# A change to a kernel

A Trainium2 kernel in raw Bass. Each change is traced through the code before it is run; then its result is given, and at the end why.

## The inputs

From the reference program:

~~~python
D_MODEL = 1024
BATCH = 1
SEQ = 2048
DEPTH = 1
DEC_BATCH = 8
DEC_SEQ = 8
PAST_LEN = 4096
PAGE_SIZE = 128
D_CONV = D_MODEL // 2
CONV_WIDTH = 3
N_HEADS = 8
HEAD_DIM = 64
N_KV_HEADS = 2
GROUP = N_HEADS // N_KV_HEADS
D_ATT = N_HEADS * HEAD_DIM
D_KV = N_KV_HEADS * HEAD_DIM
N_IDX_HEADS = 8
IDX_DIM = 64
TOPK_MAX = 256
Q_BLOCK = 128
EPS = 1e-6
NEG = -1e30
IN_SIZES = (D_CONV, D_CONV, D_CONV, D_CONV, D_ATT, D_KV, D_KV, D_ATT,
            N_IDX_HEADS * IDX_DIM, IDX_DIM, N_IDX_HEADS, D_MODEL, D_MODEL)
D_IN = sum(IN_SIZES)
kernel_name = "hybrid_conv_dsa_gated_decode_step"
_drawn_inputs = setup_inputs
def setup_inputs(seed: int = 0) -> dict:
    key = jax.random.key(seed)
    ks = jax.random.split(key, 16)
    n_pages = PAST_LEN // PAGE_SIZE
    used = DEC_BATCH * n_pages
    n_phys = used + max(1, used // 4)
    f = jnp.float32
    x_prompt = jax.random.normal(ks[0], (BATCH, SEQ, D_MODEL), f)
    x_sample = jax.random.normal(ks[1], (DEC_BATCH, DEC_SEQ, D_MODEL), f)
    cache_k = jax.random.normal(ks[2], (DEPTH, n_phys, PAGE_SIZE, N_KV_HEADS, HEAD_DIM), f)
    cache_v = jax.random.normal(ks[3], (DEPTH, n_phys, PAGE_SIZE, N_KV_HEADS, HEAD_DIM), f)
    cache_kidx = jax.random.normal(ks[4], (DEPTH, n_phys, PAGE_SIZE, IDX_DIM), f)
    state_conv = jax.random.normal(ks[5], (DEPTH, DEC_BATCH, CONV_WIDTH - 1, D_CONV), f)
    page_table = jax.random.permutation(ks[6], n_phys)[:used].reshape(DEC_BATCH, n_pages).astype(jnp.int32)
    norm_gain = 1.0 + 0.1 * jax.random.normal(ks[7], (DEPTH, D_MODEL), f)
    w_in = jax.random.normal(ks[8], (DEPTH, D_MODEL, D_IN), f) * D_MODEL ** -0.5
    conv_w = jax.random.normal(ks[9], (DEPTH, CONV_WIDTH, D_CONV), f) * CONV_WIDTH ** -0.5
    w_up_conv = jax.random.normal(ks[10], (DEPTH, D_CONV, D_MODEL), f) * D_CONV ** -0.5
    w_up_attn = jax.random.normal(ks[11], (DEPTH, D_ATT, D_MODEL), f) * D_ATT ** -0.5
    w_out = jax.random.normal(ks[12], (DEPTH, D_MODEL, D_MODEL), f) * D_MODEL ** -0.5
    final_gain = 1.0 + 0.1 * jax.random.normal(ks[13], (D_MODEL,), f)
    return {"x_prompt": x_prompt, "x_sample": x_sample, "cache_k": cache_k, "cache_v": cache_v,
            "cache_kidx": cache_kidx, "state_conv": state_conv, "page_table": page_table,
            "norm_gain": norm_gain, "w_in": w_in, "conv_w": conv_w, "w_up_conv": w_up_conv,
            "w_up_attn": w_up_attn, "w_out": w_out, "final_gain": final_gain}
def setup_inputs(seed=0):
    import zlib
    import numpy as np
    out = dict(_drawn_inputs(seed))
    spreads = {}
    factors = {}
    for name, (base, spread) in spreads.items():
        noise = np.random.default_rng([zlib.crc32(name.encode()), seed]).standard_normal(out[name].shape)
        drawn = base * np.exp(spread * noise) if base else spread * noise
        out[name] = __import__('jax').numpy.asarray(drawn.astype(out[name].dtype))
    for name, factor in factors.items():
        out[name] = (out[name] * factor).astype(out[name].dtype)
    return out
~~~

## The kernel

This version passes the check below. Parts that the changes do not touch are left out, as marked.

~~~python
from contextlib import ExitStack, contextmanager
import concourse.bass as bass
from concourse import mybir
F32 = mybir.dt.float32
I32 = mybir.dt.int32
ALU = mybir.AluOpType
ACT = mybir.ActivationFunctionType
AX_X = mybir.AxisListType.X
D = 1024
S = 2048
DB, DT = 8, 8
ST = DB * DT
DC = 512
NH, HD, NKV = 8, 64, 2
G = NH // NKV
NI, ID = 8, 64
PAGE, NPAGE = 128, 32
PAST = PAGE * NPAGE
TOPK = 256
EPS = 1e-6
P = 128
KC = D // P
NT = S // P
BAND = 512
NBAND = S // BAND
TPB = BAND // P
# ... lines 27 to 30 left out
ISCALE = float(NI) ** -0.5
# ... lines 32 to 34 left out
KVW = 2 * NKV * HD
IKW = ID + NI
class Named:
    pass
class Chain:
    def __init__(self, eng, sem):
        self.eng, self.sem, self.n = eng, sem, 0
    def done(self, ins):
        ins.then_inc(self.sem, 1)
        self.n += 1
        self.eng.wait_ge(self.sem, self.n)
class Stage:
    def __init__(self, nc, ctx, name):
        self.nc, self.ctx, self.name, self.sems = nc, ctx, name, []
    def sb(self, name, shape, dt=F32):
        return self.ctx.enter_context(self.nc.sbuf_tensor(f"{self.name}_{name}", shape, dt))
    def psum(self, name, shape):
        return self.ctx.enter_context(self.nc.psum_tensor(f"{self.name}_{name}", shape, F32))
    def sem(self, name):
        self.sems.append(self.ctx.enter_context(self.nc.semaphore(f"{self.name}_{name}")))
        return self.sems[-1]
# ... lines 56 to 62 left out
def refined_rstd(nc, v, ms, tmp, rstd, std):
    v.done(nc.vector.reciprocal(rstd, std))
    v.done(nc.vector.tensor_tensor(tmp, rstd, rstd, ALU.mult))
    v.done(nc.vector.tensor_tensor(tmp, tmp, ms, ALU.mult))
    v.done(nc.vector.tensor_scalar(tmp, tmp, -0.5, 1.5, ALU.mult, ALU.add))
    v.done(nc.vector.tensor_tensor(rstd, rstd, tmp, ALU.mult))
def stage_constants(nc, c):
    with ExitStack() as ctx:
        m = Stage(nc, ctx, "const")
        iotas, cleared, made = m.sem("iotas"), m.sem("cleared"), m.sem("made")
        keys = m.sb("keys", [P, S], I32)
        with m.round() as block:
            @block.gpsimd
            def _(pool):
                nc.gpsimd.memset(c.ident[:], 0.0).then_inc(cleared, 1)
                nc.gpsimd.iota(keys[:], [[1, S]], base=0, channel_multiplier=-1).then_inc(iotas, 1)
                pool.wait_ge(cleared, 1)
                nc.gpsimd.affine_select(out=c.ident[:], in_=c.ident[:], compare_op=ALU.not_equal, fill=1.0,
                                        base=0, pattern=[[-1, P]], channel_multiplier=1).then_inc(made, 1)
            @block.vector
            def _(dve):
                dve.wait_ge(iotas, 1)
                nc.vector.tensor_copy(c.keypos[:], keys[:]).then_inc(made, 1)
# ... lines 86 to 110 stand in the diff
        k_out = a["new_k_prompt"].rearrange("l b (t p) h d -> (l b t) p (h d)", p=P)
        v_out = a["new_v_prompt"].rearrange("l b (t p) h d -> (l b t) p (h d)", p=P)
        i_out = a["new_kidx_prompt"].rearrange("l b (t p) d -> (l b t) p d", p=P)
        with m.round() as block:
            @block.sync
            def _(sp):
                sp.dma_start(gain[:], a["norm_gain"][0:1, :].to_broadcast([P, D])).then_inc(weights, 16)
                sp.dma_start(wkv[:], win[:, :, O_K:O_K + KVW]).then_inc(weights, 16)
# ... lines 119 to 132 stand in the diff
                        sp.wait_ge(evacuated, t + 1)
                        _, ko, vo, io = dram(t)
# ... lines 135 to 242 stand in the diff
                    a["new_kidx_sample"].rearrange("l b t d -> (l b t) d"))
        tiles(1, ST, sample_dram, lambda t: (c.xsT[:], c.ksT[:], c.iksT[:], c.vs[:], c.iws[:]))
# ... lines 245 to 252 stand in the diff
        m = Stage(nc, ctx, "attn")
        qT = m.sb("qT", [P, 2, 2, 4, BAND])
        q_idx = m.sb("q_idx", [P, NI, P])
        q_att = m.sb("q_att", [P, NH, P])
        work = m.sb("work", [P, 2 * S])
        acc = work[:, 0:S]
        relu = work[:, S:2 * S].rearrange("p (n k) -> p n k", k=512)
        bias_h = relu
        prob = m.sb("prob", [P, 2, S])
        bias = m.sb("bias", [P, S])
        w_q = [x.rearrange("p (k n) -> p k n", k=KC) for x in (work[:], prob[:].rearrange("p s k -> p (s k)"))]
        probT = m.sb("probT", [P, 2, 4, P])
        later = m.sb("later", [P, P])
        att = m.sb("att", [P, NH * HD])
        attT = m.sb("attT", [P, 4, P])
        w_rest = m.sb("w_rest", [P, 2, KC, P])
        rest = m.sb("rest", [P, 3, 512])
        best = m.sb("best", [P, 8])
# ... lines 271 to 274 left out
        ps_s = m.psum("ps_s", [P, 4, 512])
        ps_p = m.psum("ps_p", [P, 2, 4, P])
        ps_o = m.psum("ps_o", [P, NH * HD])
        ps_r = m.psum("ps_r", [P, 512])
        (loaded, projected, kept, q_staged, next_staged, scored, rectified, summed, scaled,
         multiplied, biased, maxed, exped, turned, turned_kept, weighted, normalised, att_turned,
         att_kept, stored, rest_done, rest_kept, own) = [m.sem(n) for n in (
            "loaded", "projected", "kept", "q_staged", "next_staged", "scored", "rectified", "summed",
            "scaled", "multiplied", "biased", "maxed", "exped", "turned", "turned_kept",
            "weighted", "normalised", "att_turned", "att_kept", "stored", "rest_done", "rest_kept", "own")]
        w_in = [m.sem(f"w_in{s}") for s in range(2)]
        rest_stored = [m.sem(f"rest_stored{s}") for s in range(3)]
# ... lines 287 to 290 left out
        def project():
            with m.round() as block:
                @block.sync
                def _(sp):
                    for j, col in enumerate((O_IQ, O_Q)):
                        sp.dma_start(w_q[j], win[:, :, col:col + NH * HD]).then_inc(w_in[j], 16)
                    sp.wait_ge(kept, 1)
                    for g in (R_C, R_U):
                        sp.dma_start(rest_out[g].rearrange("n p t -> p n t")[:, :, 0:LEAD],
                                     zeros[:].rearrange("p (n t) -> p n t", t=LEAD)
                                     ).then_inc(stored, 16)
                    sp.wait_ge(stored, 32)
                    for j in range(2):
                        sp.wait_ge(w_in[j], 16)
                @block.tensor
                def _(pe):
                    for g in range(8):
                        if g % 4 == 0:
                            pe.wait_ge(w_in[g // 4], 16)
                        if g >= 4:
                            pe.wait_ge(projected, g - 3)
                        for k in range(KC):
                            last = nc.tensor.matmul(ps_s[:, g % 4, :], w_q[g // 4][:, k, (g % 4) * P:(g % 4 + 1) * P],
                                                    c.xnT[:, k, 0:BAND], start=(k == 0), stop=(k == KC - 1))
                        last.then_inc(loaded, 1)
                @block.scalar
                def _(act):
                    for g in range(8):
                        act.wait_ge(loaded, g + 1)
                        nc.scalar.activation(qT[:, 0, g // 4, g % 4, :], ps_s[:, g % 4, :], ACT.Copy,
                                             scale=1.0 if g < 4 else QSCALE).then_inc(projected, 1)
                @block.vector
                def _(dve):
                    v = Chain(dve, own)
                    nc.vector.memset(zeros[:], 0.0).then_inc(kept, 1)
                    nc.vector.memset(q_idx[:], 0.0)
                    nc.vector.memset(q_att[:], 0.0)
                    v.done(nc.vector.tensor_scalar(later[:], c.keypos[:, 0:P], 0.0, MASKED, ALU.is_gt, ALU.mult))
        def key_chunks(tokens):
            return [(k, min(512, tokens - k)) for k in range(0, tokens, 512)]
        def tile(T):
            b, i = divmod(T, TPB)
            fresh = T < NT
# ... lines 334 to 339 left out
            ahead = [O_IQ + i * P, O_Q + i * P] if b + 1 < NBAND else []
            done = sum(REST_LOADS[:T])
            quarters = [divmod(q, 4) for q in range(done, done + REST_LOADS[T])]
            loads = ahead + [GROUPS[g] + n * P for g, n in quarters]
# ... lines 344 to 350 left out
            with m.round() as block:
                @block.sync
                def _(sp):
                    def load(j):
                        sp.dma_start(w_rest[:, j % 2], win[:, :, loads[j]:loads[j] + P]
                                     ).then_inc(w_in[j % 2], 16)
                    for j in range(min(2, len(loads))):
                        load(j)
# ... lines 359 to 374 left out
                def _(act):
# ... lines 376 to 389 left out
                    def keep_rest(n):
                        for step in slot(n):
# ... lines 392 to 397 left out
                            if r is None:
                                nc.scalar.activation(qT[:, (b + 1) % 2, j, i, :], ps_r[:], ACT.Copy, scale=QSCALE if j else 1.0).then_inc(rest_kept, 1)
# ... lines 400 to 409 left out
                    for h in range(NH):
# ... lines 411 to 416 left out
                        for ch in range(before):
                            j = h * before + ch
                            act.wait_ge(turned, j + 1)
# ... lines 420 to 428 left out
                    if fresh:
                        if before:
                            act.wait_ge(multiplied, N)
                        for hh in range(2):
                            for kv in range(NKV):
                                nc.scalar.activation(q_att[kv * 64:kv * 64 + 64, kv * G + hh:kv * G + G:2, :],
                                                     qT[hh * 64:hh * 64 + 64, b % 2, 1, 2 * kv:2 * kv + 2,
                                                        i * P:(i + 1) * P], ACT.Copy).then_inc(next_staged, 1)
                    if T + 1 < NT:
                        nb, ni = divmod(T + 1, TPB)
                        act.wait_ge(rest_kept, len(items))
                        for hh in range(2):
                            half = slice(hh * 64, hh * 64 + 64)
                            nc.scalar.activation(q_idx[half, hh::2, :], qT[half, nb % 2, 0, :, ni * P:(ni + 1) * P],
                                                 ACT.Copy).then_inc(q_staged, 1)
                    if before:
                        act.wait_ge(att_turned, 1)
                        nc.scalar.activation(attT[:], ps_p[:, 0], ACT.Copy).then_inc(att_kept, 1)
                @block.vector
                def _(dve):
# ... lines 449 to 466 left out
                    def bias_head(h):
                        if h >= 2:
                            dve.wait_ge(turned, (h - 1) * before)
# ... lines 470 to 479 left out
                        nc.vector.tensor_scalar(negmax[:, h:h + 1], negmax[:, h:h + 1], -1.0, None,
                                                ALU.mult).then_inc(maxed, 1)
# ... lines 482 to 500 left out
                    if before:
# ... lines 502 to 504 left out
                        nc.vector.tensor_tensor(att[:].rearrange("p (h d) -> p h d", d=HD),
                                                ps_o[:].rearrange("p (h d) -> p h d", d=HD),
                                                rowsum[:].unsqueeze(2).to_broadcast([P, NH, HD]),
                                                ALU.mult).then_inc(normalised, 1)
                @block.tensor
                def _(pe):
# ... lines 511 to 537 left out
                    def transpose(h, ch):
                        j = h * before + ch
                        if j >= 2:
                            pe.wait_ge(turned_kept, j - 1)
                        for u in range(att_keys[ch][1] // P):
                            last = nc.tensor.transpose(ps_p[:, j % 2, u, :],
                                                       prob[:, h % 2, ch * 512 + u * P:ch * 512 + (u + 1) * P],
                                                       c.ident[:])
                        last.then_inc(turned, 1)
                    def weigh(h, ch):
                        j = h * before + ch
                        kv = h // G
                        pe.wait_ge(turned_kept, j + 1)
                        for u in range(att_keys[ch][1] // P):
                            t = ch * 4 + u
                            last = nc.tensor.matmul(ps_o[:, h * HD:(h + 1) * HD], probT[:, j % 2, u, :],
                                                    c.v[:, t * P + kv * HD:t * P + (kv + 1) * HD],
                                                    start=(t == 0), stop=(t == T - 1))
                        last.then_inc(weighted, 1)
# ... lines 557 to 575 left out
                    if before:
                        pe.wait_ge(normalised, 1)
                        pe.wait_ge(turned_kept, N)
                        for n in range(4):
                            last = nc.tensor.transpose(ps_p[:, 0, n, :], att[:, n * P:(n + 1) * P], c.ident[:])
                        last.then_inc(att_turned, 1)
# ... lines 582 to 584 left out
KEYS = PAST + ST
# ... lines 586 to 591 left out
        k.rows = m.sb("rows", [P, DB], I32)
# ... lines 593 to 610 left out
def sample_scores(nc, c, a, o):
    (rows, table, ints, step8, low, same_t, same_b, later, newpos, slopes) = (
        o.rows, o.table, o.ints, o.step8, o.low, o.same_t, o.same_b, o.later, o.newpos, o.slopes)
    sel, spread, iq_bd, q_bd, iw_rows, bias = o.sel, o.spread, o.iq_bd, o.q_bd, o.iw_rows, o.bias
    with ExitStack() as ctx:
        m = Stage(nc, ctx, "sidx")
        kidx = m.sb("kidx", [P, DB, TPR * ID])
        with ExitStack() as inner:
# ... lines 619 to 622 left out
            (tabled, loaded, stored, spread_in, ready, rowed, gathered, projected, kept, own) = [w.sem(n) for n in (
                "tabled", "loaded", "stored", "spread_in", "ready", "rowed", "gathered", "projected", "kept", "own")]
            win = a["w_in"].rearrange("l (k p) n -> (l p) k n", p=P)
            with w.round() as block:
# ... lines 627 to 664 left out
                def _(pe):
                    pe.wait_ge(loaded, 32)
                    for g in range(8):
                        for k in range(KC):
                            last = nc.tensor.matmul(ps[:, g, :], wq[:, g // 4, k, (g % 4) * P:(g % 4 + 1) * P],
                                                    c.xsT[:, k, :], start=(k == 0), stop=(k == KC - 1))
                    last.then_inc(projected, 1)
                @block.scalar
                def _(act):
                    act.wait_ge(projected, 1)
                    nc.scalar.activation(qs[:, 0], ps[:, 0:4, :], ACT.Copy)
                    nc.scalar.activation(qs[:, 1], ps[:, 4:8, :], ACT.Copy, scale=QSCALE).then_inc(kept, 1)
                @block.vector
                def _(dve):
# ... lines 679 to 693 left out
                    for h in range(NH):
                        v.done(nc.vector.tensor_scalar(slopes[:, h, :], same_t[0:ST, :], SLOPES[h], None, ALU.mult))
                    for b in range(DB):
                        v.done(nc.vector.tensor_scalar(spread[:, b, :], slopes[:].rearrange("p h t -> p (h t)"),
                                                       same_b[0:ST, b:b + 1], None, ALU.mult))
# ... lines 699 to 701 left out
                    dve.wait_ge(kept, 1)
                    for par in range(2):
                        for hh in range(2):
                            dst = iq_bd[par * 64:par * 64 + 64, :, par * 64:par * 64 + 64]
                            v.done(nc.vector.tensor_copy(
                                dst.rearrange("d b (n i t) -> d i n b t", i=2, t=DT)[:, hh],
                                qs[hh * 64:hh * 64 + 64, 0].rearrange("d n (b t) -> d n b t", t=DT)))
                    for kv in range(NKV):
                        for hh in range(2):
                            dst = q_bd[kv * 64:kv * 64 + 64, :, kv * 32:kv * 32 + 32]
                            v.done(nc.vector.tensor_copy(
                                dst.rearrange("d b (n i t) -> d i n b t", i=2, t=DT)[:, hh],
                                qs[hh * 64:hh * 64 + 64, 1, 2 * kv:2 * kv + 2].rearrange("d n (b t) -> d n b t", t=DT)))
# ... lines 715 to 719 left out
        ps_t = m.psum("ps_t", [P, 2, 4, P])
        ps_i = m.psum("ps_i", [P, 2, 512])
        ps_s = m.psum("ps_s", [ST, 2, 2, 512])
        (turned, kept, scored, rectified, summed, read, positioned, own, rest_done, rest_kept) = [m.sem(n) for n in (
            "turned", "kept", "scored", "rectified", "summed", "read", "positioned", "own", "rest_done", "rest_kept")]
        w_loaded = [m.sem(f"w_loaded{s}") for s in range(2)]
        rest_stored = [m.sem(f"rest_stored{s}") for s in range(4)]
# ... lines 727 to 731 left out
        with m.round() as block:
            @block.tensor
            def _(pe):
                def turn(g):
                    ch, b = items[g]
                    if g >= 2:
                        pe.wait_ge(kept, g - 1)
                    for u in range(4):
                        t = (ch * 4 + u) * 2
                        last = nc.tensor.transpose(ps_t[:, g % 2, u, :], kidx[:, b, t * ID:(t + 2) * ID], c.ident[:])
                    last.then_inc(turned, 1)
                def score_of(g):
# ... lines 744 to 746 left out
                    if ch < 4:
                        pe.wait_ge(kept, g + 1)
# ... lines 749 to 753 left out
                def sum_heads(g):
# ... lines 755 to 758 left out
                    if ch < 4:
                        for par in range(2):
                            half = slice(par * 64, par * 64 + 64)
                            last = nc.tensor.matmul(ps_s[:, ch % 2, par, :], sel[half, b, :], relu[half, g % 2, :],
                                                    start=(b == 0), stop=(b == DB - 1))
                    else:
                        last = nc.tensor.matmul(ps_s[:, 0, 0, 0:ST], sel[0:64, b, :], relu[0:64, g % 2, 0:ST],
                                                start=(b == 0), stop=(b == DB - 1))
                    last.then_inc(summed, 1)
                turn(0)
                for g in range(len(items)):
                    if g + 1 < 4 * DB:
                        turn(g + 1)
# ... lines 772 to 776 left out
            def _(act):
                for g in range(4 * DB):
                    act.wait_ge(turned, g + 1)
                    if g >= 2:
                        act.wait_ge(scored, g - 1)
                    nc.scalar.activation(keysT[:, g % 2, :], ps_t[:, g % 2].rearrange("p u k -> p (u k)"),
                                         ACT.Copy).then_inc(kept, 1)
            @block.vector
            def _(dve):
                v = Chain(dve, own)
                def rectify(g):
# ... lines 788 to 790 left out
                    if g >= 2:
                        dve.wait_ge(summed, g - 1)
                    nc.vector.tensor_scalar(relu[0:n, g % 2, 0:width], ps_i[0:n, g % 2, 0:width], 0.0,
                                            iw_rows[0:n, b:b + 1], ALU.max, ALU.mult).then_inc(rectified, 1)
                def collect(ch):
                    dve.wait_ge(summed, (ch + 1) * DB)
                    if ch == 4:
                        v.done(nc.vector.tensor_tensor(score[:, PAST:KEYS], ps_s[:, 0, 0, 0:ST], later[:], ALU.add))
                        return
                    by_key = score[:, 0:PAST].rearrange("r (p v q) -> r q v p", v=TPR // 2, q=2)
                    for par in range(2):
                        last = nc.vector.tensor_copy(by_key[:, par, ch * 4:ch * 4 + 4, :],
                                                     ps_s[:, ch % 2, par, :].rearrange("r (v p) -> r v p", p=P))
                    last.then_inc(read, 1)
                for g in range(len(items)):
                    rectify(g)
                    if g >= DB and g % DB == 1:
# ... lines 808 to 814 stand in the diff
            def _(pool):
                nc.gpsimd.iota(kpos[:], [[1, PAST]], base=-PAST, channel_multiplier=0).then_inc(positioned, 1)
            @block.sync
            def _(sp):
                def load(j):
                    g, n = loads[j]
                    sp.dma_start(w_rest[:, j % 2], win[:, :, GROUPS[g] + n * P:GROUPS[g] + (n + 1) * P]
                                 ).then_inc(w_loaded[j % 2], 16)
                load(0)
                load(1)
                for i, (j, ch) in enumerate(steps):
                    (g, n), (t0, width) = loads[j], CHUNKS[ch]
                    sp.wait_ge(rest_kept, i + 1)
                    sp.dma_start(rest_out[g][n][:, LEAD + t0:LEAD + t0 + width], rest[:, i % 4, 0:width]
                                 ).then_inc(rest_stored[i % 4], 16)
                    if ch == len(CHUNKS) - 1 and j + 2 < len(loads):
                        load(j + 2)
# ... lines 832 to 834 left out
            def _(pe):
                for i, (j, ch) in enumerate(steps):
# ... lines 837 to 840 left out
                    for k in range(KC):
                        x = c.xnT[:, k, ch * 512:(ch + 1) * 512] if ch < NBAND else c.xsT[:, k, :]
                        last = nc.tensor.matmul(ps_i[:, i % 2, 0:CHUNKS[ch][1]], w_rest[:, j % 2, k, :], x,
                                                start=(k == 0), stop=(k == KC - 1))
                    last.then_inc(rest_done, 1)
            @block.scalar
            def _(act):
                for i, (j, ch) in enumerate(steps):
# ... lines 849 to 852 left out
                    nc.scalar.activation(rest[:, i % 4, 0:width], ps_i[:, i % 2, 0:width], ACT.Copy
                                         ).then_inc(rest_kept, 1)
            @block.vector
            def _(dve):
# ... lines 857 to 860 left out
                v.done(nc.vector.tensor_scalar(bias[:], score[:], TAKEN, -BIG, ALU.not_equal, ALU.mult))
# ... lines 862 to 866 left out
                v.done(nc.vector.scalar_tensor_tensor(bias[:, PAST:KEYS], later[:], BIG / -MASKED,
                                                      bias[:, PAST:KEYS], ALU.mult, ALU.add))
def sample_attend(nc, c, a, o):
    rows, spread, q_bd, bias, attT = o.rows, o.spread, o.q_bd, o.bias, o.attT
    with ExitStack() as ctx:
        m = Stage(nc, ctx, "satt")
        R = NH * DT
# ... lines 874 to 885 left out
        ps_t = m.psum("ps_t", [P, 2, 4, P])
        ps_s = m.psum("ps_s", [R, 2, 512])
        ps_p = m.psum("ps_p", [P, 2, 8, R])
        ps_o = m.psum("ps_o", [R, P])
        ps_f = m.psum("ps_f", [HD, R])
        (indexed, staged, turned, kept, multiplied, moved, maxed, exped, p_turned, p_kept, weighted,
         normalised, att_turned, att_kept, stored, own) = [m.sem(n) for n in (
            "indexed", "staged", "turned", "kept", "multiplied", "moved", "maxed", "exped", "p_turned", "p_kept",
            "weighted", "normalised", "att_turned", "att_kept", "stored", "own")]
        k_in = [m.sem(f"k_in{u}") for u in range(2)]
        v_in = [m.sem(f"v_in{u}") for u in range(2)]
# ... lines 897 to 899 left out
        def pair(i):
            with m.round() as block:
                @block.gpsimd
                def _(pool):
                    pool.wait_ge(indexed, 1)
                    for dst, src, sems in ((keys, k_src, k_in), (values, v_src, v_in)):
                        for u in range(2):
                            pool.indirect_dma_start(dst[:, u].rearrange("p v d -> p (v d)"), None, src,
# ... lines 908 to 914 left out
                def _(pe):
                    pe.wait_ge(staged, 2)
                    def turn(u, ch):
                        g = u * NC + ch
                        if ch == 0:
                            pe.wait_ge(k_in[u], 16)
                        if g >= 2:
                            pe.wait_ge(kept, g - 1)
                        for n in range(4):
                            last = nc.tensor.transpose(ps_t[:, g % 2, n, :], keys[:, u, ch * 4 + n, :], c.ident[:])
                        last.then_inc(turned, 1)
                    def scores(u, ch):
# ... lines 927 to 929 left out
                        if ch < NC:
                            pe.wait_ge(kept, u * NC + ch + 1)
# ... lines 932 to 938 left out
                    def p_turn(u, q):
# ... lines 940 to 942 left out
                        if q < 4:
                            for n in range(8):
                                v = q * 8 + n
                                last = nc.tensor.transpose(ps_p[:, g % 2, n, :], prob[:, u, v * P:(v + 1) * P],
                                                           c.ident[0:R, 0:R])
                        else:
                            last = nc.tensor.transpose(ps_p[0:ST, g % 2, 0, :], prob[:, u, PAST:KEYS], c.ident[0:R, 0:R])
                        last.then_inc(p_turned, 1)
                    def weigh(u, q):
# ... lines 952 to 957 left out
                        if q < 4:
                            for n in range(8):
                                v = q * 8 + n
                                last = nc.tensor.matmul(ps_o[:], probT[:, g % 2, n, :], values[:, u, v, :],
                                                        start=(v == 0), stop=False)
                        else:
                            last = nc.tensor.matmul(ps_o[:], probT[0:ST, g % 2, 0, :], c.vs[:], start=False, stop=True)
                        last.then_inc(weighted, 1)
# ... lines 966 to 972 left out
                    for u in range(2):
# ... lines 974 to 982 left out
                        nc.tensor.transpose(ps_f[:], att[:, u, :], c.ident[0:R, 0:R]).then_inc(att_turned, 1)
                @block.scalar
                def _(act):
                    nc.scalar.activation(q_st[:], q_bd[:, bass.ds(i * 2, 2), :], ACT.Copy).then_inc(staged, 1)
                    nc.scalar.activation(spread_st[:], spread[:, bass.ds(i * 2, 2), :], ACT.Copy).then_inc(staged, 1)
# ... lines 988 to 991 left out
                    for u in range(2):
                        for ch in range(NC):
                            g = u * NC + ch
                            act.wait_ge(turned, g + 1)
                            if g >= 2:
                                act.wait_ge(multiplied, (g - 2) // NC * (NC + 1) + (g - 2) % NC + 1)
                            nc.scalar.activation(keysT[:, g % 2, :], ps_t[:, g % 2].rearrange("p u k -> p (u k)"),
                                                 ACT.Copy).then_inc(kept, 1)
                    exp(0)
                    exp(1)
                    for u in range(2):
                        for q in range(5):
# ... lines 1004 to 1007 left out
                            if q < 4:
                                nc.scalar.activation(probT[:, g % 2], ps_p[:, g % 2], ACT.Copy).then_inc(p_kept, 1)
                            else:
                                nc.scalar.activation(probT[0:ST, g % 2, 0, :], ps_p[0:ST, g % 2, 0, :],
                                                     ACT.Copy).then_inc(p_kept, 1)
                        act.wait_ge(att_turned, u + 1)
                        dst = attT[:].rearrange("d h (b t) -> d h b t", t=DT)[:, :, bass.ds(i * 2 + u, 1), :]
                        nc.scalar.activation(dst, ps_f[:].rearrange("d (h t) -> d h t", t=DT).unsqueeze(2),
                                             ACT.Copy).then_inc(att_kept, 1)
                    act.wait_ge(att_kept, 2)
                @block.vector
                def _(dve):
                    v = Chain(dve, own)
                    nc.vector.tensor_copy(row_ids[:], rows[:, bass.ds(i * 2, 2)]).then_inc(indexed, 1)
                    for u in range(2):
# ... lines 1023 to 1031 left out
                        nc.vector.tensor_scalar(negmax[:, u:u + 1], negmax[:, u:u + 1], -1.0, None,
                                                ALU.mult).then_inc(maxed, 1)
                    for u in range(2):
# ... lines 1035 to 1037 left out
                        for kv in range(NKV):
                            r = slice(kv * 32, kv * 32 + 32)
                            last = nc.vector.tensor_scalar(att[r, u, :], ps_o[r, kv * HD:(kv + 1) * HD],
                                                           rowsum[r, u:u + 1], None, ALU.mult)
                        last.then_inc(normalised, 1)
# ... lines 1043 to 1049 left out
def stage_merge(nc, a):
    with ExitStack() as ctx:
# ... lines 1052 to 1070 left out
        st = m.sb("st", [P, 2, 8])
        ps_u = m.psum("ps_u", [P, 4, 512])
        ps_y = m.psum("ps_y", [P, 2, D])
        (weights, next_in, az_acted, z_acted, ga_acted, gc_acted, gated, convolved, outs, x_in, upped, taken,
         merged_n, out_done, added, squared, meaned, rooted, finished, own, own_act) = [m.sem(n) for n in (
            "weights", "next_in", "az_acted", "z_acted", "ga_acted", "gc_acted", "gated", "convolved", "outs", "x_in",
            "upped", "taken", "merged_n", "out_done", "added", "squared", "meaned", "rooted", "finished", "own", "own_act")]
        stored = [m.sem(f"stored{s}") for s in range(2)]
        both = gates[:].rearrange("p (h n) t -> p h n t", h=2)
# ... lines 1080 to 1105 left out
        with m.round() as block:
            @block.sync
            def _(sp):
# ... lines 1109 to 1111 left out
                sp.dma_start(gain[:], a["final_gain"].rearrange("(a d) -> a d", a=1).to_broadcast([P, D])).then_inc(weights, 16)
# ... lines 1113 to 1128 left out
        def band(width, x_src, y_dst, following, sample=False, last=False):
            rows = min(width, P)
            nt = width // rows
            with m.round() as block:
                @block.sync
                def _(sp):
                    sp.dma_start(x[0:rows, 0:nt, :], x_src).then_inc(x_in, 16)
# ... lines 1136 to 1197 left out
                def _(dve):
# ... lines 1199 to 1214 left out
                    nc.vector.tensor_tensor(attn[:, :, 0:width], attn[:, :, 0:width], silu[:, :, 0:width],
                                            ALU.mult).then_inc(gated, 1)
                    for n in range(KC):
# ... lines 1218 to 1227 left out
                        elif n == 5:
                            dve.wait_ge(z_acted, 1)
                            nc.vector.tensor_tensor(conv[:, :, 0:width], conv[:, :, 0:width], y_conv,
                                                    ALU.mult).then_inc(convolved, 1)
                        dve.wait_ge(upped, n + 1)
                        dve.wait_ge(ga_acted, n // 2 + 1)
                        nc.vector.tensor_tensor(merged[:, n, 0:width], ps_u[:, n % 4, 0:width],
                                                gates[:, KC + n, 0:width], ALU.mult).then_inc(taken, 1)
                    for n in range(KC):
# ... lines 1237 to 1240 left out
                        nc.vector.tensor_tensor(part[:, 0:width], ps_u[:, n % 4, 0:width],
                                                gates[:, n, 0:width], ALU.mult).then_inc(taken, 1)
# ... lines 1243 to 1245 left out
                    dve.wait_ge(x_in, 16)
# ... lines 1247 to 1252 left out
                    def finish(t):
# ... lines 1254 to 1257 left out
                        nc.vector.tensor_copy(st[0:rows, s, 6:7], st[0:rows, s, 1:2]).then_inc(meaned, 1)
                        dve.wait_ge(rooted, t + 1)
                        refined_rstd(nc, v, st[0:rows, s, 1:2], st[0:rows, s, 4:5], st[0:rows, s, 3:4],
                                     st[0:rows, s, 2:3])
                        nc.vector.scalar_tensor_tensor(y[0:rows, s, :], y[0:rows, s, :], st[0:rows, s, 3:4],
                                                       gain[0:rows, :], ALU.mult, ALU.mult).then_inc(finished, 1)
# ... lines 1264 to 1267 left out
                def _(act):
# ... lines 1269 to 1275 left out
                    for t in range(nt):
# ... lines 1277 to 1280 left out
                        nc.scalar.activation(st[0:rows, s, 5:6], st[0:rows, s, 0:1], ACT.Copy).then_inc(squared, 1)
                        act.wait_ge(meaned, t + 1)
                        nc.scalar.activation(st[0:rows, s, 2:3], st[0:rows, s, 1:2], ACT.Sqrt).then_inc(rooted, 1)
# ... lines 1284 to 1292 left out
        def sb(name, shape):
            return ctx.enter_context(nc.sbuf_tensor(name, shape, F32))
        c = Named()
        c.ident = sb("ident", [P, P])
# ... lines 1297 to 1324 left out
def kernel(**inputs):
# ... lines 1326 to 1329 left out
    dram, arrays = {}, {}
    for name in INPUTS:
        x = np.ascontiguousarray(inputs[name])
        arrays[f"in_{name}"] = x
        dram[name] = nc.dram_tensor(f"in_{name}", x.shape, mybir.dt.from_np(x.dtype), kind="ExternalInput").ap()
    for name, shape in OUTPUTS.items():
        dram[name] = nc.dram_tensor(f"out_{name}", shape, F32, kind="ExternalOutput").ap()
    dram["attn_t"] = nc.dram_tensor("attn_t", (NH * HD, S + ST), F32).ap()
    dram["rest_t"] = nc.dram_tensor("rest_t", (len(GROUPS) * 512, LEAD + S + ST), F32).ap()
    dram["iw_scratch"] = nc.dram_tensor("iw_scratch", (DB, NI, DT), F32).ap()
# ... lines 1340 to 1342 left out
~~~

## The check

Each version is built for the chip and then run in the instruction-level simulator with its race detector on. The run must end, and the outputs must be finite and agree with the reference within bounds. A version can fail by a data race, a semaphore race, a deadlock, NaN or inf, wrong values, a read of memory that it has not written, or a refusal by the build. The simulator fills memory that was never written with NaN and refuses most reads of bytes that still belong to an earlier tile. The race detector takes semaphore waits and drains, with what follows from them, as order. Queue order serves between TensorE's matmuls and transposes, except in the row-tile case below; on another engine it does not order a compute instruction's write after an earlier compute instruction's read, whatever the distance. It also counts as data races, when nothing orders them, two engines on one PSUM bank and 32-partition quadrant, reads included; two matmuls from different row tiles of one tiling mode into one bank and quadrant; and two Pool instructions in which different Q7 cores both read or both write the same 16 partitions, the cores being counted from each operand's start partition. A wait on an engine's compute instruction covers its earlier compute instructions. Most reads of SBUF or PSUM bytes last written under another tensor's name are refused, padding included.

## Change 1, to the kernel above

~~~diff
--- before.py
+++ after.py
@@ -86,25 +86,27 @@
 def stage_norm(nc, c, a):
     with ExitStack() as ctx:
         m = Stage(nc, ctx, "norm")
+        XBUF = 4
+        TPR_NORM = 8
         gain = m.sb("gain", [P, D])
         wkv = m.sb("wkv", [P, KC, KVW])
         wik = m.sb("wik", [P, KC, IKW])
-        x_in = m.sb("x_in", [P, 2, D])
+        x_in = m.sb("x_in", [P, XBUF, D])
         xn = m.sb("xn", [P, 2, D])
         junk = m.sb("junk", [P, D])
         xt = m.sb("xt", [P, 2, KC, P])
         kv = m.sb("kv", [P, 2, KVW])
         ik = m.sb("ik", [P, 2, 2, ID])
-        st = m.sb("st", [P, 2, 8])
-        ps_t = m.psum("ps_t", [P, KC, P])
-        ps_kv = m.psum("ps_kv", [P, 512])
-        ps_kt = m.psum("ps_kt", [P, 4, P])
+        st = m.sb("st", [P, XBUF, 8])
+        ps_t = m.psum("ps_t", [P, 2, KC, P])
+        ps_kv = m.psum("ps_kv", [P, 2, 512])
+        ps_kt = m.psum("ps_kt", [P, 2, 2, P])
         (weights, squared, meaned, rooted, normed, turned, staged, kept, projected, evacuated,
          k_turned, k_kept, own) = [m.sem(n) for n in (
             "weights", "squared", "meaned", "rooted", "normed", "turned", "staged", "kept",
             "projected", "evacuated", "k_turned", "k_kept", "own")]
         own_act = m.sem("own_act")
-        x_ready = [m.sem(f"x_ready{s}") for s in range(2)]
+        x_ready = [m.sem(f"x_ready{s}") for s in range(XBUF)]
         stored = [m.sem(f"stored{s}") for s in range(2)]
         x_tiles = a["x_prompt"].rearrange("b (t p) d -> (b t) p d", p=P)
         win = a["w_in"].rearrange("l (k p) n -> (l p) k n", p=P)
@@ -119,14 +121,16 @@
                 sp.dma_start(wik[:], win[:, :, O_IK:O_IK + IKW]).then_inc(weights, 16)
                 sp.wait_ge(weights, 48)
         def tiles(n, rows, dram, dst):
+            def at(k):
+                return 0 <= k < n
             with m.round() as block:
                 @block.sync
                 def _(sp):
                     def load(t):
-                        if t >= 2:
-                            sp.wait_ge(normed, t - 1)
-                        sp.dma_start(x_in[0:rows, t % 2, :], dram(t)[0]).then_inc(x_ready[t % 2], 16)
-                    for t in range(min(n, 2)):
+                        if t >= XBUF:
+                            sp.wait_ge(normed, t - XBUF + 1)
+                        sp.dma_start(x_in[0:rows, t % XBUF, :], dram(t)[0]).then_inc(x_ready[t % XBUF], 16)
+                    for t in range(min(n, XBUF)):
                         load(t)
                     for t in range(n):
                         s = t % 2
@@ -135,108 +139,132 @@
                         sp.dma_start(ko, kv[0:rows, s, 0:P]).then_inc(stored[s], 16)
                         sp.dma_start(vo, kv[0:rows, s, P:2 * P]).then_inc(stored[s], 16)
                         sp.dma_start(io, ik[0:rows, s, 0, :]).then_inc(stored[s], 16)
-                        if t + 2 < n:
-                            load(t + 2)
+                        if t + XBUF < n:
+                            load(t + XBUF)
                     for s in range(min(n, 2)):
                         sp.wait_ge(stored[s], 48 * ((n + 1 - s) // 2))
                 @block.scalar
                 def _(act):
                     o = Chain(act, own_act)
-                    def root(t):
-                        s = t % 2
-                        act.wait_ge(x_ready[s], 16 * (t // 2 + 1))
-                        if t >= 2:
-                            act.wait_ge(normed, t - 1)
+                    def square(t):
+                        s = t % XBUF
+                        act.wait_ge(x_ready[s], 16 * (t // XBUF + 1))
+                        if t >= XBUF:
+                            act.wait_ge(normed, t - XBUF + 1)
                         o.done(nc.scalar.activation(junk[0:rows, :], x_in[0:rows, s, :], ACT.Square,
                                                     accum_out=st[0:rows, s, 0:1]))
                         nc.scalar.activation(st[0:rows, s, 5:6], st[0:rows, s, 0:1], ACT.Copy).then_inc(squared, 1)
+                    def root(t):
                         act.wait_ge(meaned, t + 1)
-                        nc.scalar.activation(st[0:rows, s, 2:3], st[0:rows, s, 1:2], ACT.Sqrt).then_inc(rooted, 1)
+                        nc.scalar.activation(st[0:rows, t % XBUF, 2:3], st[0:rows, t % XBUF, 1:2], ACT.Sqrt
+                                             ).then_inc(rooted, 1)
                     def keep(t):
-                        xd, kd, ikd, _, _ = dst(t)
                         act.wait_ge(staged, t + 1)
-                        nc.scalar.activation(xd, ps_t[:, :, 0:rows], ACT.Copy).then_inc(kept, 1)
+                        nc.scalar.activation(dst(t)[0], ps_t[:, t % 2, :, 0:rows], ACT.Copy).then_inc(kept, 1)
+                    def keep_keys(t):
+                        _, kd, ikd, _, _ = dst(t)
                         act.wait_ge(k_turned, t + 1)
-                        nc.scalar.activation(kd, ps_kt[:, 0, 0:rows], ACT.Copy)
-                        nc.scalar.activation(ikd, ps_kt[:, 1, 0:rows], ACT.Copy).then_inc(k_kept, 1)
-                    for t in range(n + 1):
-                        if t < n:
-                            root(t)
-                        if t >= 1:
-                            keep(t - 1)
+                        nc.scalar.activation(kd, ps_kt[:, t % 2, 0, 0:rows], ACT.Copy)
+                        nc.scalar.activation(ikd, ps_kt[:, t % 2, 1, 0:rows], ACT.Copy).then_inc(k_kept, 1)
+                    for k in range(n + 4):
+                        if at(k):
+                            square(k)
+                        if at(k - 1):
+                            root(k - 1)
+                        if at(k - 2):
+                            keep(k - 2)
+                        if at(k - 4):
+                            keep_keys(k - 4)
                 @block.vector
                 def _(dve):
                     v = Chain(dve, own)
-                    def norm(t):
-                        s = t % 2
+                    def mean(t):
+                        s = t % XBUF
                         dve.wait_ge(squared, t + 1)
-                        if t >= 2:
-                            dve.wait_ge(turned, t - 1)
                         v.done(nc.vector.tensor_scalar(st[0:rows, s, 1:2], st[0:rows, s, 5:6], 1.0 / D, EPS,
                                                        ALU.mult, ALU.add))
                         nc.vector.tensor_copy(st[0:rows, s, 6:7], st[0:rows, s, 1:2]).then_inc(meaned, 1)
+                    def norm(t):
+                        s = t % XBUF
                         dve.wait_ge(rooted, t + 1)
                         refined_rstd(nc, v, st[0:rows, s, 1:2], st[0:rows, s, 4:5], st[0:rows, s, 3:4],
                                      st[0:rows, s, 2:3])
-                        nc.vector.scalar_tensor_tensor(xn[0:rows, s, :], x_in[0:rows, s, :], st[0:rows, s, 3:4],
+                        if t >= 2:
+                            dve.wait_ge(turned, t - 1)
+                        nc.vector.scalar_tensor_tensor(xn[0:rows, t % 2, :], x_in[0:rows, s, :], st[0:rows, s, 3:4],
                                                        gain[0:rows, :], ALU.mult, ALU.mult).then_inc(normed, 1)
+                    def stage(t):
+                        dve.wait_ge(turned, t + 1)
+                        if t >= 2:
+                            dve.wait_ge(projected, t - 1)
+                        nc.vector.tensor_copy(xt[:, t % 2, :, 0:rows], ps_t[:, t % 2, :, 0:rows]).then_inc(staged, 1)
                     def evacuate(t):
                         s = t % 2
                         _, _, _, vd, iwd = dst(t)
-                        dve.wait_ge(turned, t + 1)
-                        if t >= 2:
-                            dve.wait_ge(projected, t - 1)
-                        nc.vector.tensor_copy(xt[:, s, :, 0:rows], ps_t[:, :, 0:rows]).then_inc(staged, 1)
                         dve.wait_ge(projected, t + 1)
                         if t >= 2:
                             dve.wait_ge(stored[s], 48 * (t // 2))
                             dve.wait_ge(k_turned, t - 1)
-                        nc.vector.tensor_copy(kv[0:rows, s, :], ps_kv[0:rows, 0:KVW])
-                        nc.vector.tensor_copy(vd, ps_kv[0:rows, P:2 * P])
-                        nc.vector.tensor_scalar(iwd, ps_kv[0:rows, KVW + ID:KVW + IKW], ISCALE, None, ALU.mult)
-                        nc.vector.tensor_copy(ik[0:rows, s, 0, :], ps_kv[0:rows, KVW:KVW + ID])
-                        nc.vector.tensor_copy(ik[0:rows, s, 1, :], ps_kv[0:rows, KVW:KVW + ID]).then_inc(evacuated, 1)
-                    for t in range(n + 1):
-                        if t < n:
-                            norm(t)
-                        if t >= 1:
-                            evacuate(t - 1)
+                        nc.vector.tensor_copy(kv[0:rows, s, :], ps_kv[0:rows, s, 0:KVW])
+                        nc.vector.tensor_copy(vd, ps_kv[0:rows, s, P:2 * P])
+                        nc.vector.tensor_scalar(iwd, ps_kv[0:rows, s, KVW + ID:KVW + IKW], ISCALE, None, ALU.mult)
+                        nc.vector.tensor_copy(ik[0:rows, s, 0, :], ps_kv[0:rows, s, KVW:KVW + ID])
+                        nc.vector.tensor_copy(ik[0:rows, s, 1, :], ps_kv[0:rows, s, KVW:KVW + ID]).then_inc(evacuated, 1)
+                    for k in range(n + 3):
+                        if at(k):
+                            mean(k)
+                        if at(k - 1):
+                            norm(k - 1)
+                        if at(k - 2):
+                            stage(k - 2)
+                        if at(k - 3):
+                            evacuate(k - 3)
                 @block.tensor
                 def _(pe):
-                    for t in range(n):
-                        s = t % 2
+                    def turn(t):
                         pe.wait_ge(normed, t + 1)
-                        if t >= 1:
-                            pe.wait_ge(kept, t)
+                        if t >= 2:
+                            pe.wait_ge(kept, t - 1)
                         for k in range(KC):
-                            last = nc.tensor.transpose(ps_t[:, k, 0:rows], xn[0:rows, s, k * P:(k + 1) * P],
+                            last = nc.tensor.transpose(ps_t[:, t % 2, k, 0:rows], xn[0:rows, t % 2, k * P:(k + 1) * P],
                                                        c.ident[0:rows, 0:rows])
                         last.then_inc(turned, 1)
+                    def project(t):
+                        s = t % 2
                         pe.wait_ge(staged, t + 1)
-                        if t >= 1:
-                            pe.wait_ge(evacuated, t)
+                        if t >= 2:
+                            pe.wait_ge(evacuated, t - 1)
                         for k in range(KC):
-                            nc.tensor.matmul(ps_kv[0:rows, 0:KVW], xt[:, s, k, 0:rows], wkv[:, k, :],
+                            nc.tensor.matmul(ps_kv[0:rows, s, 0:KVW], xt[:, s, k, 0:rows], wkv[:, k, :],
                                              start=(k == 0), stop=(k == KC - 1))
                         for k in range(KC):
-                            last = nc.tensor.matmul(ps_kv[0:rows, KVW:KVW + IKW], xt[:, s, k, 0:rows],
+                            last = nc.tensor.matmul(ps_kv[0:rows, s, KVW:KVW + IKW], xt[:, s, k, 0:rows],
                                                     wik[:, k, :], start=(k == 0), stop=(k == KC - 1))
                         last.then_inc(projected, 1)
+                    def turn_keys(t):
+                        s = t % 2
                         pe.wait_ge(evacuated, t + 1)
-                        if t >= 1:
-                            pe.wait_ge(k_kept, t)
-                        nc.tensor.transpose(ps_kt[:, 0, 0:rows], kv[0:rows, s, 0:P], c.ident[0:rows, 0:rows])
-                        nc.tensor.transpose(ps_kt[:, 1, 0:rows], ik[0:rows, s, :, :].rearrange("p a d -> p (a d)"),
+                        if t >= 2:
+                            pe.wait_ge(k_kept, t - 1)
+                        nc.tensor.transpose(ps_kt[:, s, 0, 0:rows], kv[0:rows, s, 0:P], c.ident[0:rows, 0:rows])
+                        nc.tensor.transpose(ps_kt[:, s, 1, 0:rows], ik[0:rows, s, :, :].rearrange("p a d -> p (a d)"),
                                             c.ident[0:rows, 0:rows]).then_inc(k_turned, 1)
-        with nc.Fori(0, NBAND) as i:
+                    for k in range(2, n + 4):
+                        if at(k - 2):
+                            turn(k - 2)
+                        if at(k - 3):
+                            project(k - 3)
+                        if at(k - 4):
+                            turn_keys(k - 4)
+        with nc.Fori(0, NT // TPR_NORM) as i:
             def dram(t):
-                u = i * TPB + t
+                u = i * TPR_NORM + t
                 return x_tiles[u], k_out[u], v_out[u], i_out[u]
             def dst(t):
-                u = i * TPB + t
+                u = i * TPR_NORM + t
                 return (c.xnT[:, :, bass.ds(u * P, P)], c.kT[:, bass.ds(u * P, P)], c.ikT[:, bass.ds(u * P, P)],
                         c.v[:, bass.ds(u * P, P)], c.iw[:, bass.ds(u * NI, NI)])
-            tiles(TPB, P, dram, dst)
+            tiles(TPR_NORM, P, dram, dst)
         def sample_dram(t):
             return (a["x_sample"].rearrange("b t d -> (b t) d"), a["new_k_sample"].rearrange("l b t h d -> (l b t) (h d)"),
                     a["new_v_sample"].rearrange("l b t h d -> (l b t) (h d)"),
@@ -245,8 +273,7 @@
 GROUPS = [O_B, O_C, O_U, O_Z, O_AZ, O_GC, O_GC + 512, O_GA, O_GA + 512]
 R_B, R_C, R_U, R_Z, R_AZ, R_GC, R_GA = 0, 1, 2, 3, 4, 5, 7
 LEAD = 2
-REST_LOADS = [0, 0, 0, 1, 1, 1, 1, 2, 2, 2, 2, 2, 3, 3, 3, 3, 2]
-BESIDE_SAMPLES = [7, 8]
+REST_LOADS = [0, 0, 0, 1, 1, 1, 1, 2, 1, 2, 2, 2, 3, 3, 3, 3, 1]
 CHUNKS = [(ch * 512, 512) for ch in range(NBAND)] + [(S, ST)]
 def stage_prompt_attention(nc, c, a):
     with ExitStack() as ctx:
@@ -808,7 +835,7 @@
                         collect(g // DB - 1)
                 collect(4)
                 dve.wait_ge(read, 4)
-        loads = [(g, n) for g in BESIDE_SAMPLES for n in range(4)]
+        loads = [divmod(q, 4) for q in range(sum(REST_LOADS), 4 * len(GROUPS))]
         steps = [(j, ch) for j in range(len(loads)) for ch in range(len(CHUNKS))]
         with m.round() as block:
             @block.gpsimd
~~~

### Trace

1. The diff, hunk by hunk.
- Hunk 1: `XBUF = 4`, `TPR_NORM = 8`. `x_in`, `st` and `x_ready` go to 4 slots. `ps_t` becomes [P,2,KC,P], `ps_kv` [P,2,512], `ps_kt` [P,2,2,P].
- Hunk 2: loads use `t % XBUF` and wait on `normed >= t-3`.
- Hunk 3: ACT splits into square, root, keep, keep_keys; DVE into mean, norm, stage, evacuate; PE into turn, project, turn_keys, all skewed. PSUM is indexed by `t % 2`. The loop runs 2 trips of 8 tiles.
- Hunk 4: `REST_LOADS` changes and `BESIDE_SAMPLES` goes.
- Hunk 5: the sample-side `loads` continue from `sum(REST_LOADS)`.

2. PSUM space. `ps_t` is 2×8×128×4 = 8192 B per partition, `ps_kv` 2×512×4 = 4096 B, `ps_kt` 2×2×128×4 = 2048 B. The total is 14336 B of 16384 B, 7 banks. The Trainium skill, "PSUM — Partial Sum Buffer", gives 8 banks of 2 KiB per partition, so this fits. All sizes are multiples of 2048 B. Each `ps_t` slot covers two banks and each `ps_kv` slot one. Both `ps_kt` slots, 1024 B each, fall in a single bank. SBUF grows by 8192 B for `x_in` and 64 B for `st`; the constants are left out, so no total can be formed.

3. Does the PE loop reach every tile? `for k in range(2, n + 4)` ends at k = n+3, so `turn_keys(k - 4)` reaches n-1. ACT's `range(n + 4)` reaches `keep_keys(n-1)` and DVE's `range(n + 3)` reaches `evacuate(n-1)`. With n = 1, PE runs turn(0), project(0), turn_keys(0) at k = 2, 3, 4. Each counting semaphore gets n increments.

4. Deadlock? The queue orders, n = 8:
- ACT: sq0; sq1 root0; sq2 root1 keep0; sq3 root2 keep1; sq4 root3 keep2 kk0; and so on.
- DVE: mean0; mean1 norm0; mean2 norm1 stage0; mean3 norm2 stage1 evac0; mean4 norm3 stage2 evac1.
- PE: turn0; turn1 proj0; turn2 proj1 tk0; turn3 proj2 tk1.
keep0 needs staged ≥ 1; stage0 needs mean2 (sq2, earlier on ACT), norm1 (root1) and turn0. All precede it. mean3 needs sq3, which follows keep0. turn2 needs norm2 and kept ≥ 1. tk0 needs evac0, which needs only proj0. sq4 needs load(4), which SP issues after evacuated ≥ 1 and normed ≥ 1; evac0 sits before mean4 on DVE. kk0 needs tk0, which sits behind proj1 (stage1). evac2 needs stored[0] ≥ 48 and k_turned ≥ 1, both available. In general square(k) needs evacuate(k-4), issued at DVE step k-1, ahead of mean(k). No cycle appears.

5. `x_in` and `x_ready`. `load(t)` for t ≥ 4 waits `normed >= t - 3`, the end of norm(t-4), the last reader of the slot; square(t-4) precedes it through squared and rooted. `x_ready[s]` reaches 16 then 32, and the second DMA on a slot starts only after the first was consumed. One DMA per semaphore is in flight.

6. `st` slots. square(t) rewrites columns 0 and 5 after `normed >= t - 3`. mean(t) rewrites column 1 after `squared >= t + 1`, which follows norm(t-4) and root(t-4) by that same wait. root(t) rewrites column 2 after meaned, hence after refined_rstd(t-4). The dropped `turned` wait at the head of norm now stands directly before the write of `xn[.., t % 2]`: `turned >= t - 1` is turn(t-2), the earlier reader.

7. `ps_t`. turn(t) waits `kept >= t - 1`, the end of keep(t-2), which itself waited `staged >= t - 1`. Both readers of the slot are done. DVE's stage(t) reads slot t%2 and ACT's keep(t) reads it only after `staged >= t + 1`. Stage(t+1) and turn(t+1) use the other slot, in other banks. This holds.

8. `ps_kv`, `xt`, `kv`, `ik`. project(t) waits `evacuated >= t - 1`; a wait on evacuate's last copy covers the earlier four. KVW + IKW = 256 + 72 = 328 ≤ 512. The second group's start clears bits, not data, and the first group is finished by then. stage(t) waits `projected >= t - 1` before rewriting `xt`. evacuate(t) waits `stored[s] >= 48 * (t // 2)` and `k_turned >= t - 1`. The final wait is 48×4 = 192 for both slots, and each slot has 4 tiles.

9. `ps_kt`. Slot 0 is bytes 0–1023 and slot 1 bytes 1024–2047 of one bank. The writer:
`nc.tensor.transpose(ps_kt[:, s, 0, 0:rows], kv[0:rows, s, 0:P], ...)`, after `evacuated >= t + 1` and, for t ≥ 2 only, `k_kept >= t - 1`.
The reader:
`nc.scalar.activation(kd, ps_kt[:, t % 2, 0, 0:rows], ACT.Copy)`, after `k_turned >= t + 1`.
Is tk1 (slot 1, all 128 partitions) ordered against kk0 (slot 0, all 128 partitions)? The old wait `k_kept >= t` is gone, and t = 1 has no `k_kept` wait.

10. Could another wait carry the order? Before tk1, PE has waited on normed ≥ 4 and kept ≥ 2 (turn3), staged ≥ 3 (proj2), evacuated ≥ 2. kept ≥ 2 is keep1, ACT step 3. normed ≥ 4 follows root3, and evac1 follows mean4, hence sq4. sq4, root3 and keep2 all stand before kk0 in ACT step 4, so none implies that kk0 has finished. In the other direction, kk0 waits only `k_turned >= 1`, and keep2 waits staged ≥ 3, which follows turn2 and proj0, both before tk1. Nothing orders the two. The PSUM page warns that a different address in the same bank and quadrant still collides, and the check counts two engines on one bank and quadrant as a data race. The pair repeats for every t: tk(t) waits for kk(t-2), never kk(t-1). It first occurs in trip i = 0.

11. `Fori(0, 16 // 8)` gives u = 0..15, matching NT. The reset of semaphores between rounds is in `m.round()`, which is left out.

12. `REST_LOADS`. The old list sums to 28, with groups 7 and 8 (8 quarters) beside the samples: 36 = 4×9. The new list sums to 0+0+0+1+1+1+1+2+1+2+2+2+3+3+3+3+1 = 26. The sample side takes q = 26..35, that is (6,2), (6,3), (7,0)..(8,3), 10 loads and 50 steps. Every quarter is produced once. The prompt side's step lists and the sample side's waits on `w_loaded` and `rest_stored` are left out.

13. Weighing. Space, counts, deadlock and the SBUF slots close on printed lines. The `ps_kt` slots share one bank, and no chain of waits orders PE's turn_keys(1) against ACT's keep_keys(0). The missing order follows from the waits and does not depend on the schedule, and it arises in the norm stage, before the attention stages changed by hunks 4 and 5. The forecast is a data race, a PSUM bank conflict on `ps_kt`.

Verdict before the run: it fails with a data race (chance of passing: 5 in 100).

### Result

The version failed with a data race.

~~~text
PsumBankConflict: PSUM bank conflict (core 0): PE WRITE(norm_ps_kt) and the earlier Activation READ(norm_ps_kt) both use PSUM bank 6, partitions 0-31, and nothing orders them: the earlier instruction is Activation instruction #19 and engine PE is only synchronized with Activation instructions through #16.
Prior Instruction I-384 : ACT Activation out=[dt.float32@ikT_set:R[Activation_tmp_382][[2048, 128], [1, 128]]] in=[dt.float32@norm_ps_kt_set+128:[[512, 128], [1, 128]], 0, 1, 0] func=ActivationFunctionType.Copy  update:S[norm_k_kept]++1
Current Instruction I-933 :  PE Matmult wait:S[norm_evacuated]>=2 out=[dt.float32@norm_ps_kt_set+256:[[512, 128], [1, 128]]] in=[dt.float32@ident_set:[[128, 128], [1, 128]], dt.float32@norm_kv_set+256:[[512, 128], [1, 128]]] start_tensor_calc=True stop_tensor_calc=True is_transpose=True tile_size=(128, 128) tile_position=(0, 0) 
~~~

## Trying a fix

Steps 9 and 10 found this fault. Bank 6 holds both slots of `norm_ps_kt`: PE writes offset 256 after `norm_evacuated` >= 2, unordered against Activation instruction #19's read at offset 128. A repair can give each slot one bank; the allocation line supplies it and keeps the skew.

~~~diff
--- before.py
+++ after.py
@@ -101,5 +101,5 @@
         ps_t = m.psum("ps_t", [P, 2, KC, P])
         ps_kv = m.psum("ps_kv", [P, 2, 512])
-        ps_kt = m.psum("ps_kt", [P, 2, 2, P])
+        ps_kt = m.psum("ps_kt", [P, 2, 4, P])
         (weights, squared, meaned, rooted, normed, turned, staged, kept, projected, evacuated,
          k_turned, k_kept, own) = [m.sem(n) for n in (
~~~

Each `ps_kt` slot becomes 4 x 128 x 4 = 2048 B, one whole bank, and `k_kept >= t - 1` already orders reuse of the same slot. The space total rises to 8192 + 4096 + 4096 = 16384 B, exactly eight banks, as the attention stage also uses. All `ps_kt` indices stay valid. The remaining risk is a second fault, likely in left-out waits that must suit the ten sample-side loads and fifty steps. Chance of passing: 88 in 100.

The patched version passed the check.

The run confirms that one bank per `ps_kt` slot cures the fault and that no other fault was hidden behind it for the check; the patched version was not run on a chip. No wait is added, so the skewed order stays whole. It gives up the norm stage's last free PSUM bank. The forecast's risk about waits beside the ten loads and fifty steps was a guess at left-out lines, and did not come about.

## Why change 1 failed

The rule is in the Trainium skill, "PSUM — Partial Sum Buffer": two engines on one bank and quadrant need ordering, even at disjoint columns. Before the change `pe.wait_ge(k_kept, t)` supplied it. By that page a chip is harmed when the two accesses overlap in time: it raises `PSUM_COLLISION`, and colliding reads mostly return wrong data (not run).

The trace in hindsight. Steps 2, 9 and 10 decided it, and they hold. The message's last synchronized Activation instruction is `root(3)`, which PE reaches through `normed >= 4`, as step 10 traced; the reader comes three instructions later, as the `ikd` copy.

Step 2 took the tensors to be allocated one after another from a bank boundary; the bank number in the message agrees with that. Steps 11 and 12 left open what rests on left-out lines (`m.round()`, the step lists and the waits for `loads`). The patched version keeps those lines and passed, which settles them for the check.

To carry over. When a PSUM tensor is double-buffered by `t % 2` and the writer's wait is relaxed to the reader of tile t-2, compute the bytes per slot. Slots that share a 2 KiB bank and a 32-partition quadrant still need the writer ordered against a reader of the other slot on another engine.
